# A change to a kernel

A Trainium2 kernel in Tile. Each change is traced through the code before it is run; then its result is given, and at the end why.

## The inputs

From the reference program:

~~~python
D_MODEL = 1024
BATCH = 1
SEQ = 512
DEPTH = 1
D_MIX = D_MODEL
CONV_W = D_MIX // 4
LRU_W = (D_MIX - CONV_W) // 2
GLA_V = D_MIX - CONV_W - LRU_W
CONV_K = 31
LRU_CONV_K = 4
LRU_BLOCKS = 6
LRU_BW = LRU_W // LRU_BLOCKS
LRU_C = 8.0
GLA_HEADS = 4
GLA_DV = GLA_V // GLA_HEADS
GLA_DK = GLA_DV // 2
GLA_RANK = 16
GLA_TAU = 16.0
GLA_CHUNK = 64
IN_WIDTH = 2 * CONV_W + 2 * LRU_W + 2 * GLA_HEADS * GLA_DK + GLA_V + GLA_RANK + GLA_V
N_GROUPS = 4
EXPERTS_PER_GROUP = 4
TOP_K = 2
D_EXPERT = D_MODEL // 2
EPS = 1e-6
DEPTH_2 = 2
GRID_W = 64
NA_HEADS = 8
NA_HEAD_DIM = 64
NA_WIN_ROWS = 8
NA_WIN_COLS = 16
NA_QCOL_BLOCK = NA_WIN_COLS
NA_KCOL_BLOCK = 2 * NA_WIN_COLS
SW_HEADS = 8
SW_KV_HEADS = 2
SW_HEAD_DIM = 64
SW_WINDOW = 128
SW_BLOCK = 128
REL_BUCKETS = 32
REL_MAX_DIST = 128
D_FF = 2816
N_BRANCHES = 2
NEG = -1e30
NA_WIDTH = NA_HEADS * NA_HEAD_DIM
SW_Q_WIDTH = SW_HEADS * SW_HEAD_DIM
SW_KV_WIDTH = SW_KV_HEADS * SW_HEAD_DIM
_drawn_inputs = setup_inputs
def setup_inputs(seed=0):
    out = dict(first_inputs(seed))
    for name, value in second_inputs(seed + 1).items():
        if name != "x":
            out[name + "_2"] = value
    return out
def setup_inputs(seed=0):
    import zlib
    import numpy as np
    out = dict(_drawn_inputs(seed))
    spreads = {}
    factors = {'g_mix': 6.214,
     'conv_dw_b': 7.455,
     'conv_ln_g': 8.0,
     'conv_ln_b': 8.0,
     'lru_conv_b': 6.082,
     'lru_b_a': 8.0,
     'lru_b_i': 8.0,
     'gla_b_gate': 8.0,
     'gla_norm_g': 8.0,
     'g_ffn': 5.124,
     'b_route_group': 8.0,
     'b_route_expert': 8.0,
     'mix_norm_2': 4.49,
     'b_gate_2': 8.0,
     'na_q_norm_2': 8.0,
     'na_k_norm_2': 8.0,
     'na_rpb_2': 5.418,
     'sw_q_norm_2': 8.0,
     'sw_k_norm_2': 8.0,
     'sw_sink_2': 8.0,
     't5_rel_table_2': 8.0}
    for name, (base, spread) in spreads.items():
        noise = np.random.default_rng([zlib.crc32(name.encode()), seed]).standard_normal(out[name].shape)
        drawn = base * np.exp(spread * noise) if base else spread * noise
        out[name] = __import__('jax').numpy.asarray(drawn.astype(out[name].dtype))
    for name, factor in factors.items():
        out[name] = (out[name] * factor).astype(out[name].dtype)
    return out
~~~

## The kernel

This version passes the check below. Parts that the changes do not touch are left out, as marked.

~~~python
import itertools
import math
from contextlib import ExitStack
import numpy as np
import concourse.bacc as bacc
import concourse.bass as bass
import concourse.tile as tile
from concourse import mybir
from concourse.bass_utils import run_bass_kernel_spmd
F32 = mybir.dt.float32
F32R = mybir.dt.float32r
I32 = mybir.dt.int32
AF = mybir.ActivationFunctionType
OP = mybir.AluOpType
# ... lines 15 to 17 left out
EPS = 1e-6
NEG = -1e30
P = 128
# ... lines 21 to 28 stand in the diff
def _ap(a, off, dims):
    return bass.AP(tensor=a.tensor, offset=a.offset + off, ap=[list(d) for d in dims])
class K:
    def __init__(self, ctx, tc, A):
        self.tc, self.nc, self.A = tc, tc.nc, A
        pool = lambda name, bufs, **kw: ctx.enter_context(tc.tile_pool(name=name, bufs=bufs, **kw))
        self.cpool = pool("const", 1)
# ... lines 36 to 42 left out
        self.ident = self.const([P, P], "ident")
        nc.gpsimd.memset(self.ident, 0.0)
        nc.gpsimd.affine_select(self.ident, self.ident, pattern=[[1, P]], compare_op=OP.not_equal,
                                fill=1.0, base=0, channel_multiplier=-1)
        self.ones_d = self.const([P, 1], "ones_d")
# ... lines 48 to 57 stand in the diff
    def const(self, shape, name, dt=F32):
        return self.cpool.tile(shape, dt, name=name, tag=name)
    def phase(self, ctx, name, tiles, raws=0):
        self.tpool = ctx.enter_context(self.tc.tile_pool(name=name, bufs=1, reuse_waits="tile"))
        self.tbufs, self.raws, self.nraw = tiles, raws, 0
        return self.tpool
    def t(self, dt=F32, name="t"):
        return self.tpool.tile([P, 512], dt, name=self.nm(name), tag="t", bufs=self.tbufs)
    def after(self, *ins):
        ctx = ExitStack()
        for i in ins:
            ctx.enter_context(self.tc.issue_after(i.ins))
        return ctx
    def xt(self, dt=F32):
        return self.xpool.tile([P, 512], dt, name=self.nm("x"), tag="x", bufs=13)
    def small(self, shape, name, dt=F32, bufs=4):
        return self.spool.tile(shape, dt, name=self.nm(name), tag=name, bufs=bufs)
    PS = {"mm": 2, "s": 2, "pt": 2, "o": 2}
    live = {}
    def free(self, tag, n=1):
        self.live[tag] -= n
    def ps(self, tag, held=False):
        if held:
            self.live[tag] = self.live.get(tag, 0) + 1
        return self.pspool.tile([P, 512], F32, name=self.nm(tag), tag=tag, bufs=self.PS[tag])
    def weights(self, src, width=2048):
        return self.convert(self.raw(src, width), width)
    def convert(self, raw, width=2048, parts=2):
        nc = self.nc
        hi = self.wpool.tile([P, 2048], F32R, name=self.nm("hi"), tag="hi", bufs=3)
        lo = self.wpool.tile([P, 2048], F32R, name=self.nm("lo"), tag="lo", bufs=3)
        for n in range(parts):
            c = slice(n * width // parts, (n + 1) * width // parts)
# ... lines 91 to 102 stand in the diff
        mm(out, lhsT=lhs[0], rhs=rhs[0], start=first, stop=False)
        mm(out, lhsT=lhs[0], rhs=rhs[1], start=False, stop=False)
        mm(out, lhsT=lhs[1], rhs=rhs[0], start=False, stop=last)
    def inv_sqrt(self, src, n, name, wide=None, scale=None, ready=False):
        v = self.nc.vector
        x, y, w = (self.small([P, n], name + c) for c in "xyw")
        if scale is None:
            scale = 1.0
        if n == 1:
            v.tensor_scalar(x, src, 0.5 * scale, 0.5 * EPS, op0=OP.mult, op1=OP.add)
            v.tensor_scalar(w.bitcast(I32), x.bitcast(I32), 1, None, op0=OP.logical_shift_right)
            v.tensor_scalar(y.bitcast(I32), w.bitcast(I32), -1.0, float(0x5F3759DF - 0x400000 - 2 ** 31), op0=OP.mult, op1=OP.add)
            for i in range(3):
                v.scalar_tensor_tensor(w, x, y, y, op0=OP.mult, op1=OP.mult)
                v.scalar_tensor_tensor(y, w, 1.5, y, op0=OP.subtract, op1=OP.mult)
            return y
        if ready:
            x = src
        else:
            v.tensor_scalar(x, src, scale, EPS, op0=OP.mult, op1=OP.add)
        v.tensor_scalar(w.bitcast(I32), x.bitcast(I32), 1, None, op0=OP.logical_shift_right)
        v.tensor_scalar(y.bitcast(I32), w.bitcast(I32), -1.0, float(0x5F3759DF), op0=OP.mult, op1=OP.add)
        for i in range(3):
            v.tensor_tensor(w, x, y, op=OP.mult)
            v.scalar_tensor_tensor(w, w, -0.5, y, op0=OP.mult, op1=OP.mult)
            if i == 2 and wide is not None:
                w, y = (a[:, :, None].to_broadcast(list(wide.shape)) for a in (w, y))
                v.scalar_tensor_tensor(wide, w, 1.5, y, op0=OP.add, op1=OP.mult)
                return wide
            v.scalar_tensor_tensor(y, w, 1.5, y, op0=OP.add, op1=OP.mult)
        return y
# ... lines 134 to 175 left out
def block2(k, x, l, out=None, first=None):
    nc, A = k.nc, k.A
    def operand(i, g, hi, lo):
        h, o = k.t(F32R, "xh"), k.t(F32R, "xl")
        nc.scalar.activation(h, x[i], AF.Identity, scale=g[:, i:i + 1])
        nc.vector.scalar_tensor_tensor(o, x[i], g[:, i:i + 1], h.bitcast(F32), op0=OP.mult, op1=OP.subtract)
        hi.append(h)
        lo.append(o)
    def norm_operands(g):
        hi, lo = [], []
        ssum = None
        for i in range(KT):
            operand(i, g, hi, lo)
            sq = k.t(name="sq")
            nc.gpsimd.tensor_tensor(sq, x[i], x[i], op=OP.mult)
            if ssum is not None:
                nc.gpsimd.tensor_tensor(sq, sq, ssum, op=OP.add)
            ssum = sq
        return hi, lo, ssum
    def spread(y):
# ... lines 196 to 202 stand in the diff
    def first_scale(squares):
        gained = k.t(name="sq")
# ... lines 205 to 212 left out
        ps = k.ps("pt")
        for j, a in enumerate((squares[-1], gained)):
# ... lines 215 to 217 left out
        nc.vector.tensor_scalar(both[:, 0:4], ps[:, 0:4], EPS, None, op0=OP.add)
# ... lines 219 to 224 left out
        ps = k.ps("pt")
# ... lines 226 to 230 left out
    def ffn(pre, final, first=None):
        gu, dn = A[pre + "_gu"], A[pre + "_dn"]
        ready = []
        if first:
            hi, lo, squares = [], [], []
            ready += first.head
            def arrive(i):
                operand(i, k.final_g2, hi, lo)
                sq = k.t(name="sq")
                nc.scalar.activation(sq, x[i], AF.Square)
                squares.append(sq)
            arrive(0)
            arrive(1)
        else:
            hi, lo, ssum = norm_operands(k.g2[pre][:, l])
            rs = row_scale(ssum)
        r = None
        todo = []
# ... lines 249 to 255 stand in the diff
            nc.scalar.copy(h, u)
            nc.vector.tensor_tensor(o, u, h.bitcast(F32), op=OP.subtract)
            hid.append((h, o))
        for half in range(2):
            hid = []
            for f in range(half * FH, (half + 1) * FH):
                whi, wlo = ready.pop(0) if ready else k.weights(gu[l, f])
                pg, pu = (k.ps("o"), k.ps("o")) if f == 2 else (k.ps("mm"), k.ps("s"))
                for i in range(KT):
# ... lines 265 to 267 left out
                    if first and f == 0:
# ... lines 269 to 287 left out
                if first and f == 2:
                    r1 = next(rs)
# ... lines 290 to 294 left out
            for d in range(KT):
# ... lines 296 to 300 left out
                y = k.xt()
# ... lines 302 to 307 left out
    def head_norm(ps, tag, r, gain, natural, done):
# ... lines 309 to 313 left out
        k.free(tag)
        sq = k.t(name="sq")
        nc.scalar.activation(sq, z, AF.Square)
# ... lines 317 to 335 stand in the diff
    def na_bias(h):
        raw = k.tpool.tile([P, 272], F32, name=k.nm("braw"), tag="braw", bufs=2)
        nc.gpsimd.dma_start(raw, k.na_src[l * 8 + h].rearrange("j r c n -> (j r c) n"))
        b = k.tpool.tile([P, 3, 4, 8, 8], F32, name=k.nm("bna"), tag="bna", bufs=2)
        for ty, off, order in ((0, 16, ((0, 4, 0),)), (1, 8, ((0, 1, 3), (1, 4, 0))), (2, 0, ((0, 4, 0),))):
            src = raw[:, off:off + 256].rearrange("p (r s c) -> p s r c", r=8, s=4)
            for s0, s1, g0 in order:
                m = k.na_mask[:, ty, s0:s1]
                nc.gpsimd.tensor_tensor(b[:, ty, s0:s1], src[:, g0:g0 + s1 - s0],
                                        m[:, :, None, :].to_broadcast([P, s1 - s0, 8, 8]), op=OP.add)
        return b.rearrange("p t s r c -> p t (s r c)")
    def transposed(grp, evac):
        pt = k.ps("pt", True)
        for a, src in enumerate(grp):
            nc.tensor.transpose(pt[:, P * a:P * a + P], src, k.ident)
# ... lines 351 to 355 left out
    def na_head(h, q, kk, vt, b, po, done):
# ... lines 357 to 359 left out
        for pair in range(2):
# ... lines 361 to 363 left out
            for c2 in range(2):
# ... lines 365 to 370 left out
                else:
                    g1, g2 = (4, 1) if cb == 1 else (6, 3)
# ... lines 373 to 410 left out
    def split(ps, view=None):
# ... lines 412 to 415 left out
        else:
            src = nat(ps)
# ... lines 418 to 420 left out
    def sw_head(hq, q, kk, vt, po, done):
# ... lines 422 to 444 left out
        nc.scalar.activation(sk, mx, AF.Exp, bias=sink)
# ... lines 446 to 453 left out
        for c0 in range(0, len(chunks), 4):
            grp = chunks[c0:c0 + 4]
            yield "pt", 1
            pT = transposed([pp[n][:, P * j:P * j + P] for n, _, j, _ in grp], c0 != 4)
            yield 0.5, 0.9
            for a, (n, kb, j, nj) in enumerate(grp):
                nc.tensor.matmul(po[half, P * n:P * n + P], lhsT=vt[:, P * kb + 64 * g:P * kb + 64 * g + 64],
                                 rhs=pT[:, P * a:P * a + P], start=j == 0, stop=j == nj - 1)
# ... lines 462 to 467 stand in the diff
        rs = row_scale(ssum)
        vt, ona, osw, gates = [], [None] * 4, [None] * 4, []
# ... lines 470 to 480 left out
        def heads(i, q, kk, vals, res, head, args, view):
# ... lines 482 to 484 left out
            def done():
                left[0] -= 1
                if not left[0]:
                    res[i] = split(po, view)
                    k.free("o")
            for a in args:
                yield from head(*a, po, done)
        def na_ready(i):
            if ("q", i) in st and ("k", i) in st:
                bias = [na_bias(h) for h in (2 * i, 2 * i + 1)]
                il.chain(heads(i, None, None, None, ona, na_head,
                               [(h, st["q", i], st["k", i], vt, b) for h, b in zip((2 * i, 2 * i + 1), bias)], None))
        def sw_ready(i):
            if ("sq", i) in st and "sk" in st and "sv" in st:
                il.chain(heads(i, None, None, None, osw, sw_head,
                               [(hq, st["sq", i], st["sk"], st["sv"]) for hq in (i, 4 + i)], "natural"))
        def put(key, ready):
# ... lines 502 to 507 stand in the diff
                if ("sq", i) in st and not st.get(("swd", i)) and "sk" in st and "sv" in st:
                    st["swd", i] = True
                    sw_ready(i)
        def values(vn):
            yield 0, 0.8
            yield "pt", 1
            pt = k.ps("pt", True)
            for n in range(4):
                nc.tensor.transpose(pt[:, P * n:P * n + P], vn[:, P * n:P * n + P], k.ident)
            vs = k.t(name="v")
            nc.scalar.copy(vs, pt)
            k.free("pt")
# ... lines 520 to 522 left out
        def fill():
# ... lines 524 to 555 left out
            for n in range(2, 17):
# ... lines 557 to 559 left out
                for j in range(2):
                    yield from proj(blk, j)
                    ps = st["ps"]
                    if n < 6:
                        i = n - 2
                        key, gain = (("q", i), k.na_qg) if j else (("k", i), k.na_kg)
# ... lines 566 to 614 left out
        for d in range(KT):
# ... lines 616 to 621 left out
            y = k.xt()
            nc.vector.scalar_tensor_tensor(y, ps, 0.5, x[d], op0=OP.mult, op1=OP.add)
            x[d] = y
    ffn("ffn1", False, first)
    mix()
    ffn("ffn2", out is not None)
def block2_consts(k, first):
    nc, A = k.nc, k.A
    k.g2 = {}
    for n in ("ffn1", "mix", "ffn2"):
        k.g2[n] = k.const([P, 2, KT], "g2" + n)
        nc.sync.dma_start(k.g2[n], A["g2_" + n])
    gf = first.v["g_final"]
    k.final_g2 = k.const([P, KT], "final_g2")
    nc.vector.tensor_tensor(k.final_g2, gf, k.g2["ffn1"][:, 0], op=OP.mult)
    k.final_sq = k.const([P, KT], "final_sq")
# ... lines 638 to 647 stand in the diff
    nc.sync.dma_start(k.hbgate, A["bgate2"])
    nc.vector.tensor_scalar(k.hbgate, k.hbgate, 0.5, None, op0=OP.mult)
    k.na_mask = k.const([P, 3, 4, 8], "na_mask")
    nc.sync.dma_start(k.na_mask, A["na_mask"])
    tab = k.const([32, 8], "t5tab")
# ... lines 653 to 657 left out
    ps = k.ps("pt")
# ... lines 659 to 661 left out
    line = k.dpool.tile([8, 512], F32, name="sw_vec", tag="sw_vec")
# ... lines 663 to 671 left out
class Block1:
    def __init__(self, k, ctx):
        self.k, self.nc, self.A = k, k.nc, k.A
# ... lines 675 to 678 left out
    def row(self, off, n):
        t = self.k.t(name="row")
        self.nc.gpsimd.dma_start(t[:, :n], _ap(self.A["rows"], off, [[0, P], [1, n]]))
        return t
    def mix(self):
        k, nc, A, v = self.k, self.nc, self.A, self.v
# ... lines 685 to 689 left out
    def _mix(self, pool):
        k, nc, A, v = self.k, self.nc, self.A, self.v
# ... lines 692 to 722 left out
            pt = k.ps("pt")
# ... lines 724 to 729 left out
        for i in range(KT):
            if i < 3:
                raw = k.raw(A["ada0"][i])
            else:
                raw = k.wpool.tile([P, 2048], F32R, name=k.nm("ada"), tag=("hi", "lo")[i % 2], bufs=3).bitcast(F32)
                nc.sync.dma_start(raw, A["ada0"][i])
            for q in range(4):
                src = raw[:, 512 * q:512 * q + 512]
# ... lines 738 to 749 left out
        hi, lo = [], []
# ... lines 751 to 789 left out
        def conv_norm():
            yield 0, 45.0
            yield "pt", 1
            pmn = k.ps("pt", True)
            for i in range(2):
                nc.tensor.matmul(pmn, lhsT=ones_c, rhs=us[i], start=i == 0, stop=i == 1)
            sq = []
            for i in range(2):
                nc.vector.tensor_tensor(us[i], us[i], pmn, op=OP.subtract)
                q = k.t(name="sq")
                nc.scalar.activation(q, us[i], AF.Square)
                sq.append(q)
            k.free("pt")
            yield 1.8, 2.5
            yield "pt", 1
            ps = k.ps("pt", True)
            for t in range(4):
                for i in range(2):
                    nc.tensor.matmul(ps[:, t:t + 1], lhsT=sq[i][:, P * t:P * t + P], rhs=ones_c[:, 0:1],
                                     start=i == 0, stop=i == 1)
            y = k.inv_sqrt(ps[:, :4], 4, "rs")
            k.free("pt")
            yield 1.8, 2.0
            yield "pt", 1
# ... lines 814 to 820 stand in the diff
                nc.scalar.activation(th, us[i], AF.Tanh, scale=lnh[:, i:i + 1], bias=lnh[:, 2 + i:3 + i])
                nc.vector.tensor_scalar(z, us[i], v["ln"][:, i:i + 1], v["ln"][:, 2 + i:3 + i], op0=OP.mult, op1=OP.add)
                nc.vector.scalar_tensor_tensor(z, th, 1.0, z, op0=OP.add, op1=OP.mult)
                mixed[i] = split2(z)
            k.free("pt")
            yield 0.9, 0
        c4 = k.const([P, 3], "c4")
# ... lines 828 to 830 left out
        nc.scalar.activation(e3, e3, AF.Exp)
# ... lines 832 to 916 left out
        def gla():
# ... lines 918 to 921 left out
                ps = k.ps("pt", True)
# ... lines 923 to 953 left out
            for h in range(4):
                p, hh = divmod(h, 2)
                rows = slice(64 * hh, 64 * hh + 64)
# ... lines 957 to 974 left out
                pt = k.ps("pt", True)
# ... lines 976 to 985 left out
            for p in range(2):
                yield "s", 2
                kv = [k.ps("s", True) for _ in range(2)]
                for t in range(4):
                    for par in range(2):
                        pr = slice(64 * par, 64 * par + 64)
                        for hh in range(2):
                            rows = slice(64 * hh, 64 * hh + 64)
# ... lines 994 to 998 left out
                for c in range(7):
                    for hh in range(2):
                        rows = slice(64 * hh, 64 * hh + 64)
                        e = slice(96 * hh, 96 * hh + 96)
                        src = kv[c % 2][rows, 96 * (c // 2):96 * (c // 2) + 96]
                        if c == 0:
                            nc.vector.tensor_copy(st[rows, 0, e], src)
                        else:
                            nc.vector.scalar_tensor_tensor(st[rows, c, e], st[rows, c - 1, e], dec[p][rows, c:c + 1],
                                                           src, op0=OP.mult, op1=OP.add)
# ... lines 1009 to 1013 left out
            for t in range(4):
# ... lines 1015 to 1026 left out
                o, sq = k.t(name="go"), k.t(name="sq")
# ... lines 1028 to 1044 left out
                pt = k.ps("pt", True)
# ... lines 1046 to 1068 left out
        W, WT = A["win_fm"], A["win_tm"]
# ... lines 1070 to 1092 left out
        def lru_in(b):
            blk = k.weights(W[4 + b])
# ... lines 1095 to 1103 left out
        with k.after(last_p):
            na_windows(k)
        def consts():
            block2_consts(k, self)
            yield 0
# ... lines 1109 to 1115 stand in the diff
            il.fill(parts[n] if ORDER.split().count(n) == 1 else step(parts[n]))
        il.run()
        self.mixed = mixed
    def ada_sum(self, ps, raw, kt, stop=True):
        self.nc.tensor.matmul(ps, lhsT=self.cact[:, kt:kt + 1].to_broadcast([P, P]), rhs=raw, start=kt == 0,
# ... lines 1121 to 1136 stand in the diff
                g = self.row(ROW_G_FFN + 512 * h, 512)
# ... lines 1138 to 1160 stand in the diff
        for j, n in enumerate(("g2", "sh2")):
            for h in range(2):
                nc.gpsimd.dma_start(line[j:j + 1, 512 * h:512 * h + 512], self.rows[n][h][0:1])
        cols = k.small([P, 2, KT], "cols", bufs=1)
        nc.gpsimd.dma_start(cols, _ap(line, 0, [[1, P], [D, 2], [P, KT]]))
        w, u = (k.t(name="wr2")[:, :160].rearrange("p (k n) -> p k n", n=20) for _ in range(2))
# ... lines 1167 to 1173 left out
        ps = k.ps("o", True)
        nc.tensor.matmul(ps[:, :20], lhsT=k.ones, rhs=shift, start=True, stop=True)
        nc.vector.tensor_tensor(self.brow, self.brow, ps[:, :20], op=OP.add)
        k.free("o")
        yield 0.2
    def out_first(self, mixed):
        k = self.k
# ... lines 1181 to 1195 stand in the diff
        self.k.mm3(ps, [a[:, tk] for a in z], [a[:, c] for a in self.out_blks[i // 4]], first, last)
    def out_project(self):
        k, nc, A, x, mixed, rows = self.k, self.nc, self.A, self.x, self.mixed, self.rows
        v = nc.vector
        ss = k.small([P, 8], "ss", bufs=2)
        self.hrows = k.dpool.tile([S, D], F32, name="moe_h", tag="moe_h")
# ... lines 1202 to 1208 stand in the diff
                nc.tensor.transpose(pt[:, P * i:P * i + P], x[t][h][:, P * i:P * i + P], k.ident)
            xT = k.t(name="hT")
# ... lines 1211 to 1218 left out
        def norm(t):
            s1 = k.small([P, 1], "s1")
            v.tensor_tensor(s1, ss[:, 2 * t:2 * t + 1], ss[:, 2 * t + 1:2 * t + 2], op=OP.add)
            return k.inv_sqrt(s1, 1, "r1", scale=1.0 / D)
        def store(t, h, z):
            nc.gpsimd.dma_start(self.hrows[P * t:P * t + P, 512 * h:512 * h + 512], z)
        todo, xT = [], []
# ... lines 1226 to 1250 left out
            v.tensor_tensor(m, ps, rows["gt1"][h], op=OP.mult)
# ... lines 1252 to 1263 left out
                        v.scalar_tensor_tensor(z[j], x[t][j], r, rows["g2"][j], op0=OP.mult, op1=OP.mult)
                        nc.gpsimd.tensor_tensor(z[j], z[j], rows["sh2"][j], op=OP.add)
# ... lines 1266 to 1273 left out
    def route(self):
        k, nc, A = self.k, self.nc, self.A
        v, lg = nc.vector, self.lg
        c1 = lambda n: k.small([P, 4], n, bufs=1)
        c16 = lambda n: k.small([P, 4, 4, 4], n, bufs=1)
        def spare(n):
# ... lines 1280 to 1284 left out
        above, same = (k.t(name="set")[:, :320].rearrange("p (s a b) -> p s a b", a=4, b=4) for _ in range(2))
        place = k.small([P, 4, 5, 4], "place", bufs=1)
        v.tensor_tensor(same, other, one, op=OP.is_equal)
        v.tensor_tensor(above, other, one, op=OP.is_gt)
        v.tensor_tensor(same, same, self.earlier[:, None, :, :].to_broadcast([P, 20, 4, 4]), op=OP.mult)
        v.tensor_tensor(above, above, same, op=OP.add)
# ... lines 1291 to 1322 left out
        self.index = self.tokens_of(self.rank)
        for _ in self.spare:
# ... lines 1325 to 1329 left out
        first = self.first[:, None, :].to_broadcast([P, 4, 16])
        v.tensor_tensor(tmp, eo, both(first), op=OP.mult)
# ... lines 1332 to 1355 left out
    def tokens_of(self, rank):
        k, nc = self.k, self.nc
        ps = k.ps("o")
# ... lines 1359 to 1363 left out
                nc.tensor.matmul(ps[:, :16], lhsT=sel[:, c], rhs=self.teo[:, j, t, :],
                                 start=j == 0 and t == 0, stop=j == 1 and t == 3)
# ... lines 1366 to 1374 stand in the diff
    def turn(self, rows):
        k, nc = self.k, self.nc
        xe = []
        for g in range(2):
            pt = k.ps("pt")
            for i in range(4):
                nc.tensor.transpose(pt[:, P * i:P * i + P], rows[:, 512 * g + P * i:512 * g + P * i + P], k.ident)
            h, o = k.t(F32R, "xh"), k.t(F32R, "xl")
            nc.scalar.copy(h, pt)
            nc.vector.tensor_tensor(o, pt, h.bitcast(F32), op=OP.subtract)
# ... lines 1385 to 1398 left out
    def down(self, g, weights, tags=("o", "o")):
        k, nc = self.k, self.nc
        pt = k.ps("pt")
        for f in range(4):
            nc.tensor.transpose(pt[:, P * f:P * f + P], g[:, P * f:P * f + P], k.ident)
        h, o = k.t(F32R, "hh"), k.t(F32R, "hl")
        nc.scalar.copy(h, pt)
        nc.vector.tensor_tensor(o, pt, h.bitcast(F32), op=OP.subtract)
        yield
        po = [k.ps(n) for n in tags]
        for f in range(4):
            fs = slice(P * f, P * f + P)
            for q in range(2):
                k.mm3(po[q], (h[:, fs], o[:, fs]), weights(), f == 0, f == 3)
            if f == 1:
# ... lines 1414 to 1420 stand in the diff
    def moe(self):
        with ExitStack() as ctx:
            self.k.phase(ctx, "moe", MT, MR)
            self._moe()
    def moe_consts(self):
        k, nc = self.k, self.nc
        self.before = k.const([P, P], "before")
        nc.gpsimd.affine_select(self.before, k.ones, pattern=[[1, P]], compare_op=OP.is_gt, fill=0.0, base=0,
                                channel_multiplier=-1)
        self.slots = k.const([P, P], "slots")
        nc.gpsimd.iota(self.slots, pattern=[[1, P]], base=0, channel_multiplier=0, allow_small_or_imprecise_dtypes=True)
        self.first = k.const([P, 16], "first")
        nc.gpsimd.iota(self.first, pattern=[[P, 16]], base=0, channel_multiplier=0, allow_small_or_imprecise_dtypes=True)
        self.tok = k.const([P, 4], "tok")
        nc.gpsimd.iota(self.tok, pattern=[[P, 4]], base=0, channel_multiplier=1, allow_small_or_imprecise_dtypes=True)
        self.earlier = k.const([P, 4, 4], "earlier")
        nc.gpsimd.affine_select(self.earlier, k.ones[:, :16].rearrange("p (a b) -> p a b", a=4), pattern=[[1, 4], [-1, 4]],
                                compare_op=OP.is_gt, fill=0.0, base=0, channel_multiplier=0)
        self.brow = k.const([P, 20], "brow")
        nc.gpsimd.dma_start(self.brow, _ap(self.A["rows"], ROW_ROUTE, [[0, P], [1, 20]]))
    def _moe(self):
        k, nc, W = self.k, self.nc, self.A["moe"]
        order = []
# ... lines 1444 to 1453 stand in the diff
        def stream():
            for n in range(len(order)):
                while len(ready) < 3 and raws:
                    convert()
                w = ready.pop(0)
                for j in range(4):
# ... lines 1460 to 1469 stand in the diff
        def store(e, po):
            nc.gpsimd.dma_start(self.y[e], self.rows_of(po))
        for e in range(14):
            rows[e + 2] = self.gather(self.index[:, e + 2:e + 3])
            g[e] = self.gate_up(xe.pop(e), weights)
            if e < NL:
                self.late_slots(e)
            xe[e + 1] = self.turn(rows.pop(e + 1))
            if e:
                *_, po = self.down(g.pop(e - 1), weights)
# ... lines 1480 to 1483 left out
        g[14] = self.gate_up(xe.pop(14), weights)
        xe[15] = self.turn(rows.pop(15))
# ... lines 1486 to 1489 left out
        next(d14)
        next(add)
        g[15] = self.gate_up(xe.pop(15), weights)
        d15 = self.down(g.pop(15), weights, ("mm", "s"))
        next(d14)
        next(d15)
        self.late_rows(0, next(d14))
        next(d15)
        self.head = [k.weights(self.A["ffn1_gu"][0, 0])]
        for _ in add:
            pass
        self.residual(next(d15))
    def late_slots(self, n):
        k, nc = self.k, self.nc
        e = 16 - NL + n
        def wide(cols):
# ... lines 1506 to 1512 stand in the diff
        nc.vector.tensor_scalar(o, rank, 1.0, self.tok[:, 0:1], op0=OP.subtract, op1=OP.is_equal)
        w, j = k.small([P, 1], "slotw", bufs=NL), k.t(name="slotw")
        nc.vector.tensor_tensor_reduce(j, wide(self.late_w), o.bitcast(F32), 1.0, 0.0, OP.mult, OP.add, w)
        self.late.append([o, w])
    natural = staticmethod(lambda a: a.rearrange("p (r g c) -> p r g c", g=8, r=8))
    grouped = staticmethod(lambda a: a.rearrange("p (g r c) -> p r g c", g=8, r=8))
    def late_rows(self, n, po):
        k, nc = self.k, self.nc
        for q in range(2):
            y, h, o = k.t(name="y"), k.t(F32R, "late"), k.t(F32R, "late")
            nc.vector.scalar_tensor_tensor(y, po[q], self.late[n][1], self.rows["gt2"][q], op0=OP.mult, op1=OP.mult)
            nc.scalar.copy(h, y)
            nc.vector.tensor_tensor(o, y, h.bitcast(F32), op=OP.subtract)
            self.late[n].append((h, o))
    def residual(self, po):
        k, nc = self.k, self.nc
        banks = []
        def late(i, n):
# ... lines 1531 to 1536 left out
                banks.append(k.ps(("pt", "o", "pt", "o", "mm", "s")[len(banks) % 6]))
# ... lines 1538 to 1553 left out
    def combine(self, rank, late=0):
# ... lines 1555 to 1557 left out
        slot, w, i, sloti = c8("slot"), c8("wk"), c8("in"), c8("sloti", I32)
        v.tensor_scalar(slot, rank, 0.0, float(P - 1), op0=OP.max, op1=OP.min)
        v.tensor_tensor(i, slot, rank, op=OP.is_equal)
        if late:
            v.scalar_tensor_tensor(i, self.ebase, float(P * (16 - late)), i, op0=OP.is_lt, op1=OP.mult)
        v.tensor_tensor(w, self.w, i, op=OP.mult)
        v.tensor_tensor(slot, slot, self.ebase, op=OP.add)
        v.tensor_tensor(slot, slot, i, op=OP.mult)
        v.tensor_copy(sloti, slot)
        y = self.y.rearrange("e p d -> (e p) d")
# ... lines 1568 to 1574 stand in the diff
            return both
        def add(t, both):
            for h in range(2):
                xt = self.x[t][h]
                c = slice(512 * h, 512 * h + 512)
                for j in range(2):
                    wt = w[:, 4 * j + t:4 * j + t + 1]
                    if h==0 and t<2:
                        nc.scalar.mul(both[j][:, c], both[j][:, c], wt)
# ... lines 1584 to 1590 stand in the diff
            add(t, got.pop(0))
            if t + ahead < 4:
                got.append(fetch(t + ahead))
            if t == 1:
                yield
    def more(self):
        k, nc, A, tc = self.k, self.nc, self.A, self.k.tc
        tab = k.dpool.tile([P, 16], I32, name="index", tag="index")
        more_y = k.dpool.tile([16, P, D], F32, name="more_y", tag="more_y")
        most = nc.values_load(self.most[0:1, 0:1], min_val=0, max_val=S)
        W = A["moe"]
        def weights(e):
            for b in range(6):
                for j in range(4):
                    raw, hi, lo = k.t(name="mraw"), k.t(F32R, "mhi"), k.t(F32R, "mlo")
                    nc.sync.dma_start(raw, W[bass.ds(e, 1), b].rearrange("o p n -> (o p) n")[:, 512 * j:512 * j + 512])
# ... lines 1607 to 1609 left out
        with tc.If(most > P):
            first, self.y = self.y, more_y
            for b in range(1, 4):
# ... lines 1613 to 1615 left out
                with tc.For_i(0, 16, 1) as e:
                    idx = k.small([P, 1], "idx1", I32, bufs=1)
# ... lines 1618 to 1656 left out
    slot = lambda c0, h, g: np.concatenate([c0 + 48 * h + ar(48), g])
# ... lines 1658 to 1667 left out
    for c0 in (1664, 2064):
# ... lines 1669 to 1719 left out
        blocks.append(np.stack([b.reshape(P, 2048) for b in bl]))
# ... lines 1721 to 1763 left out
        block2(k, x, 0, first=b)
        block2(k, x, 1, out)
def kernel(**inputs):
# ... lines 1767 to 1769 left out
    A = {n: nc.dram_tensor(f"in_{n}_dram", v.shape, mybir.dt.from_np(v.dtype), kind="ExternalInput").ap()
# ... lines 1771 to 1777 left out
~~~

## The check

Each version is built for the chip and then run in the instruction-level simulator with its race detector on. The run must end, and the outputs must be finite and agree with the reference within bounds. A version can fail by a data race, a semaphore race, a deadlock, NaN or inf, wrong values, a read of memory that it has not written, or a refusal by the build. The simulator fills memory that was never written with NaN and refuses most reads of bytes that still belong to an earlier tile. Tile gives a tile its slot at its first write; tiles of one tag take their slots in the order in which the code first writes them, while other ready work may be reordered; a deadlock over slots is found when the kernel is built. The race detector takes semaphore waits and drains, with what follows from them, as order. Queue order serves between TensorE's matmuls and transposes, except in the row-tile case below; on another engine it does not order a compute instruction's write after an earlier compute instruction's read, whatever the distance. It also counts as data races, when nothing orders them, two engines on one PSUM bank and 32-partition quadrant, reads included; two matmuls from different row tiles of one tiling mode into one bank and quadrant; and two Pool instructions in which different Q7 cores both read or both write the same 16 partitions, the cores being counted from each operand's start partition. A wait on an engine's compute instruction covers its earlier compute instructions. Most reads of SBUF or PSUM bytes last written under another tensor's name are refused, padding included.

## Change 1, to the kernel above

~~~diff
--- before.py
+++ after.py
@@ -21,8 +21,8 @@
 S = 512
 D = 1024
 KT = D // P
-MT, MR, MB = 19, 3, 8
-ORDER = "c0 q1 v l0 q0 r1 c1 r2 r2 r1 g r0 w l2 l1 r0 k r3 w o"
+MT, MR, MB = 19, 3, 7
+ORDER = "c0 q1 v l0 q0 r1 c1 r2 r2 r1 g r0 w l2 l1 r0 k w o"
 NL = 2
 FF = 22
 FH = 11
@@ -48,10 +48,12 @@
         nc.vector.memset(self.ones_d, 1.0 / D)
         self.ones = self.const([P, P], "ones")
         nc.gpsimd.memset(self.ones, 1.0)
-        self.head_ones = self.const([P, 2], "head_ones")
+        self.eps = self.const([P, 1], "eps")
+        nc.vector.memset(self.eps, EPS)
+        self.head_ones = self.const([P, P], "head_ones")
         nc.vector.memset(self.head_ones, 0.0)
         for i in range(2):
-            nc.vector.memset(self.head_ones[64 * i:64 * i + 64, i:i + 1], 1.0 / 64)
+            nc.vector.memset(self.head_ones[64 * i:64 * i + 64, 64 * i:64 * i + 64], 1.0 / 64)
     def nm(self, s):
         self.n += 1
         return f"{s}{self.n}"
@@ -91,12 +93,12 @@
             nc.scalar.copy(hi[:, c], raw[:, c])
             nc.vector.tensor_tensor(lo[:, c], raw[:, c], hi[:, c].bitcast(F32), op=OP.subtract)
         return hi, lo
-    def raw(self, src, width=2048):
+    def raw(self, src, width=2048, engine=None):
         n = self.nraw % (3 + self.raws)
         self.nraw += 1
         pool, bufs = (self.wpool, 3) if n < 3 else (self.tpool, self.raws)
         raw = pool.tile([P, 2048], F32, name=self.nm("raw"), tag="raw", bufs=bufs)
-        self.nc.sync.dma_start(raw[:, :width], src)
+        (engine or self.nc.sync).dma_start(raw[:, :width], src)
         return raw
     def mm3(self, out, lhs, rhs, first, last):
         mm = self.nc.tensor.matmul
@@ -196,7 +198,7 @@
         ps = k.ps("pt")
         for t in range(4):
             nc.tensor.matmul(ps[:, P * t:P * t + P], lhsT=y[:, t:t + 1].to_broadcast([P, P]), rhs=k.ident,
-                             start=True, stop=True)
+                             start=True, stop=True, is_transpose=True)
         r = k.t(name="r")
         nc.scalar.copy(r, ps)
         return r
@@ -249,7 +251,7 @@
         def evacuate(pg, pu, hid):
             g, u = k.t(name="g"), k.t(name="u")
             nc.vector.tensor_tensor(g, pg, r, op=OP.mult)
-            nc.scalar.activation(g, g, AF.Silu)
+            k.silu = nc.scalar.activation(g, g, AF.Silu)
             nc.vector.tensor_tensor(u, pu, r, op=OP.mult)
             nc.gpsimd.tensor_tensor(u, u, g, op=OP.mult)
             h, o = k.t(F32R, "hh"), k.t(F32R, "hl")
@@ -317,19 +319,17 @@
         yield 0, 1.6
         yield "pt", 1
         ms = k.ps("pt", True)
-        for t in range(4):
-            nc.tensor.matmul(ms[:, 2 * t:2 * t + 2], lhsT=sq[:, P * t:P * t + P], rhs=k.head_ones, start=True, stop=True)
-        k.inv_sqrt(ms[:, :8], 8, "hn", sq.rearrange("p (a b) -> p a b", b=64))
+        nc.tensor.matmul(ms, lhsT=k.head_ones, rhs=sq, start=True, stop=True)
+        y = k.t(name="hy")
+        nc.scalar.activation(y, ms, AF.Ln, bias=k.eps)
+        nc.scalar.activation(y, y, AF.Exp, scale=-0.5)
+        nc.scalar.activation(sq, y, AF.Square)
+        nc.vector.scalar_tensor_tensor(sq, ms, EPS, sq, op0=OP.add, op1=OP.mult)
         k.free("pt")
-        yield 0.9, 2.6
-        yield "pt", 1
-        ms = k.ps("pt", True)
-        for t in range(4):
-            nc.tensor.matmul(ms[:, P * t:P * t + P], lhsT=sq[:, P * t:P * t + P], rhs=k.ident, start=True, stop=True)
-        nc.vector.scalar_tensor_tensor(z, z, gain, ms, op0=OP.mult, op1=OP.mult)
-        k.free("pt")
-        yield 0.9, 1.0
-        done(z)
+        nc.vector.scalar_tensor_tensor(sq, sq, 3.0, y, op0=OP.subtract, op1=OP.mult)
+        nc.vector.scalar_tensor_tensor(z, z, gain, sq, op0=OP.mult, op1=OP.mult)
+        yield 0.9, 0
+        yield from done(z)
     def softmax_tail(p, lo, hi, nmx, sm, col):
         nc.scalar.activation(p[:, lo:hi], p[:, lo:hi], AF.Exp, bias=nmx[:, col:col + 1],
                              accum_out=sm[:, col:col + 1])
@@ -462,6 +462,8 @@
             yield 0.9, 0
         done()
     def mix():
+        with k.after(k.silu):
+            nc.scalar.preload_act_table_set("natural_log_exp_and_others")
         hi, lo, ssum = norm_operands(k.g2["mix"][:, l])
         W = A["win2"]
         il = Interleave(k)
@@ -502,6 +504,7 @@
             def done(z):
                 st[key] = z
                 ready()
+                yield 0, 0
             return done
         def sw_all():
             for i in range(4):
@@ -638,10 +641,10 @@
     nc.vector.tensor_tensor(k.final_sq, gf, gf, op=OP.mult)
     hg = k.const([P, 8], "hg")
     nc.sync.dma_start(hg, A["head_gains"])
-    sc = k.const([P, 4], "hgs")
-    nc.vector.tensor_scalar(sc, hg[:, 0:4], 0.125, None, op0=OP.mult)
-    k.na_qg, k.sw_qg = sc[:, 0:2], sc[:, 2:4]
-    k.na_kg, k.sw_kg = hg[:, 4:6], hg[:, 6:8]
+    sc = k.const([P, 8], "hgs")
+    nc.vector.tensor_scalar(sc[:, 0:4], hg[:, 0:4], -0.5 * 0.125, None, op0=OP.mult)
+    nc.vector.tensor_scalar(sc[:, 4:8], hg[:, 4:8], -0.5, None, op0=OP.mult)
+    k.na_qg, k.sw_qg, k.na_kg, k.sw_kg = (sc[:, n:n + 2] for n in range(0, 8, 2))
     k.sink = k.const([P, 16], "sink")
     nc.sync.dma_start(k.sink, _ap(A["sink"], 0, [[0, P], [1, 16]]))
     k.hbgate = k.const([P, 32], "hbgate")
@@ -814,7 +817,7 @@
             ps = k.ps("pt", True)
             for t in range(4):
                 nc.tensor.matmul(ps[:, P * t:P * t + P], lhsT=y[:, t:t + 1].to_broadcast([P, P]), rhs=k.ident,
-                                 start=True, stop=True)
+                                 start=True, stop=True, is_transpose=True)
             for i in range(2):
                 nc.vector.tensor_tensor(us[i], us[i], ps, op=OP.mult)
                 th, z = k.t(name="th"), k.t(name="z")
@@ -1109,7 +1112,7 @@
         self.rows, self.cact = {}, cact
         parts = {"c0": conv(0), "c1": conv(1), "q0": qk_in(0), "q1": qk_in(1), "v": v_in(), "l0": lru_in(0),
                  "l1": lru_in(1), "l2": lru_in(2), "g": gates(), "k": consts(), "w": self.router(), "o": self.out_first(mixed)}
-        for i, n in enumerate(("gt1", "sh2", "g2", "gt2")):
+        for i, n in enumerate(("gt1", "sh2", "g2")):
             parts[f"r{i}"] = self.ada_row(n)
         step = lambda g: (yield next(g))
         for n in ORDER.split():
@@ -1121,16 +1124,16 @@
                               stop=stop and kt == KT - 1)
     def ada_row(self, name):
         k, nc, A = self.k, self.nc, self.A
-        s = ("gt1", "sh2", "g2", "gt2").index(name)
+        s = ("gt1", "sh2", "g2").index(name)
         self.rows[name] = []
-        for h in range(1 if name == "gt2" else 2):
+        for h in range(2):
             b = self.row((2 * s + h) * 512, 512)
             ps = k.ps("mm", True)
             for q in range(2):
                 raw = k.raw(A["ada1"][2 * s + h, q])
                 for i in range(4):
                     self.ada_sum(ps, raw[:, 512 * i:512 * i + 512], 4 * q + i)
-            o = k.xt() if name == "gt2" else k.t(name="mrow")
+            o = k.t(name="mrow")
             nc.vector.tensor_tensor(o, ps, b, op=OP.add)
             k.free("mm")
             if name == "g2":
@@ -1138,23 +1141,25 @@
                 nc.vector.scalar_tensor_tensor(o, o, 1.0, g, op0=OP.add, op1=OP.mult)
             self.rows[name].append(o)
             yield 7.0
-    def gt2_half(self):
-        k, nc, A = self.k, self.nc, self.A
-        ps, b = k.ps("s"), self.row(7 * 512, 512)
+    def gt2_half(self, h):
+        k, nc, src = self.k, self.nc, self.A["ada1"][6 + h]
+        ps, b = k.ps("s"), self.row((6 + h) * 512, 512)
         raws = []
-        for n in range(KT):
-            if n % 4 == 0:
+        for n in range(2):
+            if h:
                 raws += [k.t(name="ada") for _ in range(4)]
                 for i in range(4):
-                    nc.sync.dma_start(raws[n + i], A["ada1"][7, n // 4][:, 512 * i:512 * i + 512])
+                    nc.sync.dma_start(raws[4 * n + i], src[n][:, 512 * i:512 * i + 512])
+            else:
+                raw = k.raw(src[n])
+                raws += [raw[:, 512 * i:512 * i + 512] for i in range(4)]
         yield
         for n in range(KT):
             self.ada_sum(ps, raws[n], n)
-            if n == KT - 1:
-                o = k.xt()
-                nc.vector.tensor_tensor(o, ps, b, op=OP.add)
-                self.rows["gt2"].append(o)
-            yield
+            yield 0.86
+        o = k.xt()
+        nc.vector.tensor_tensor(o, ps, b, op=OP.add)
+        self.rows["gt2"].append(o)
     def router(self):
         k, nc = self.k, self.nc
         line = k.dpool.tile([2, D], F32, name="row2", tag="row2")
@@ -1181,15 +1186,20 @@
         self.out_blks = [k.weights(self.A["wout"][0, q]) for q in range(2)]
         self.out_ps = [k.ps("mm", True) for _ in range(2)]
         todo = list(range(KT))
+        self.rows["gt2"] = []
+        spare = self.gt2_half(0)
+        next(spare)
         while todo:
             i = next((i for i in todo if mixed[i]), None)
             if i is None:
-                yield None
+                yield next(spare, None)
                 continue
             todo.remove(i)
             for t, ps in enumerate(self.out_ps):
                 self.out_mm(ps, mixed[i], i, t, len(todo) == KT - 1, not todo)
             yield 1.3
+        for _ in spare:
+            pass
         k.free("mm", 2)
     def out_mm(self, ps, z, i, t, first, last):
         tk, c = slice(P * t, P * t + P), slice((i % 4) * 512, (i % 4 + 1) * 512)
@@ -1202,7 +1212,7 @@
         self.lg = k.small([P, 4, 20], "lg", bufs=1)
         part = k.small([P, 4, 20], "lgpart", bufs=1)
         pl = k.ps("o")
-        self.spare = self.gt2_half()
+        self.spare = self.gt2_half(1)
         def turned(t, h):
             pt = k.ps("pt")
             for i in range(4):
@@ -1366,9 +1376,11 @@
         idx = k.small([P, 16], "index", I32, bufs=4)
         nc.vector.tensor_copy(idx, ps[:, :16])
         return idx
-    def gather(self, idx):
-        k, nc = self.k, self.nc
-        rows = k.tpool.tile([P, D], F32, name=k.nm("xg"), tag="rows", bufs=MB)
+    def rows_tile(self, name, first=False):
+        return self.k.tpool.tile([P, D], F32, name=self.k.nm(name), tag="row1" if first else "rows", bufs=1 if first else MB)
+    def gather(self, idx, first=False):
+        nc = self.nc
+        rows = self.rows_tile("xg", first)
         nc.gpsimd.indirect_dma_start(out=rows, out_offset=None, in_=self.hrows,
                                      in_offset=bass.IndirectOffsetOnAxis(ap=idx, axis=0))
         return rows
@@ -1414,7 +1426,7 @@
                 yield
         yield po
     def rows_of(self, po):
-        y = self.k.tpool.tile([P, D], F32, name=self.k.nm("y"), tag="rows", bufs=MB)
+        y = self.rows_tile("y")
         for q in range(2):
             self.nc.vector.tensor_tensor(y[:, 512 * q:512 * q + 512], po[q], self.rows["gt2"][q], op=OP.mult)
         return y
@@ -1444,10 +1456,9 @@
         for e in range(17):
             order += [(e, b) for b in range(4) if e < 16] + [(e - 1, b) for b in (4, 5) if e]
         raws, ready = self.ahead, []
-        k.nraw = len(raws)
         todo = iter(order[len(raws):])
-        def load(n):
-            raws.extend(k.raw(W[b]) for b in itertools.islice(todo, n))
+        def load(n, engine=None):
+            raws.extend(k.raw(W[b], engine=engine) for b in itertools.islice(todo, n))
         def convert():
             ready.append(k.convert(raws.pop(0), parts=2))
             load(1)
@@ -1460,10 +1471,15 @@
                     yield [a[:, 512 * j:512 * j + 512] for a in w]
         weights = stream().__next__
         self.y = k.dpool.tile([16 - NL, P, D], F32, name="moe_y", tag="moe_y")
+        for _ in range(3):
+            ready.append(k.convert(raws.pop(0)))
+        k.nraw = 0
+        load(3)
+        load(1)
+        rows = {0: self.gather(self.index[:, :1], True)}
+        load(MR-1, nc.gpsimd)
         self.more()
-        load(MR)
-        convert()
-        rows = {e: self.gather(self.index[:, e:e + 1]) for e in range(2)}
+        rows[1] = self.gather(self.index[:, 1:2])
         xe, g = {0: self.turn(rows.pop(0))}, {}
         self.late, self.xT = [], []
         add = self.combine(self.rank, NL)
@@ -1506,7 +1522,7 @@
             ps = k.ps("pt")
             for t in range(4):
                 nc.tensor.matmul(ps[:, P * t:P * t + P], lhsT=cols[:, t, e:e + 1].to_broadcast([P, P]), rhs=k.ident,
-                                 start=True, stop=True)
+                                 start=True, stop=True, is_transpose=True)
             return ps
         rank = wide(self.late_rank)
         o = k.t(F32R, "slots")
@@ -1568,7 +1584,7 @@
         def fetch(t):
             both = []
             for j in range(2):
-                b = k.tpool.tile([P, D], F32, name=k.nm("yg"), tag="rows", bufs=MB)
+                b = self.rows_tile("yg", late and t == j == 0)
                 nc.gpsimd.indirect_dma_start(out=b, out_offset=None, in_=y, in_offset=bass.IndirectOffsetOnAxis(
                     ap=sloti[:, 4 * j + t:4 * j + t + 1], axis=0))
                 both.append(b)
@@ -1584,7 +1600,7 @@
                         nc.gpsimd.tensor_tensor(xt, xt, both[j][:, c], op=OP.add)
                     else:
                         v.scalar_tensor_tensor(xt, both[j][:, c], wt, xt, op0=OP.mult, op1=OP.add)
-        ahead = MB // 2 if late else 1
+        ahead = 4 if late else 1
         got = [fetch(t) for t in range(ahead)]
         yield
         for t in range(4):
~~~

### Trace

1. Inventory of the diff.
   - `MB` goes 8 to 7 and `r3` leaves `ORDER`.
   - `k.eps` [P,1] is new. `head_ones` grows from [P,2] to [P,P].
   - `raw` takes an issuing engine.
   - `spread`, `conv_norm` and `late_slots` add `is_transpose=True` on `pt` banks.
   - `k.silu` is recorded, and `mix` preloads an activation table behind it.
   - `head_norm` uses one matmul plus Ln/Exp and a new `t` tile `hy`. `done` becomes a generator.
   - The gains move into `hgs` [P,8] with factor -0.5.
   - `ada_row` loses `gt2`. `gt2_half(h)` takes both halves, half 0 inside `out_first` on tag `s`.
   - `gather`, `rows_of` and `fetch` go through `rows_tile`, with new tag `row1`, 1 buffer.
   - `_moe` reorders its conversions, loads, first gather and `more()`.

2. Space. In the moe pool, rows were 8 × 4096 = 32768 B; now 7 × 4096 + 1 × 4096 = 32768 B. Constants gain 504 B (`head_ones`), 4 B (`eps`) and 16 B (`hgs`). The `hn` smalls (3 tags × 4 buffers × 32 B = 384 B) disappear from the printed code. Growth is small before padding, and the full total cannot be formed.

3. Does `head_norm` compute the same value? `head_ones[64i:64i+64, 64i:64i+64] = 1/64` and zero elsewhere, so `ms[m, n]` is the mean square over the 64 partitions of m's head, already broadcast. M = 128 and N = 512 fill one bank. With x = ms + EPS, `y` = exp(-0.5 ln x). Then `sq` = y², `sq` = x·y², `sq` = (x·y² - 3)·y, and the last line multiplies by `gain`. With gain' = -0.5·gain this is gain·y·(1.5 - 0.5·x·y²), one Newton step. The sign is right, and the loose activation tables are corrected to second order. EPS keeps Ln's argument positive.

4. Gains: `for n in range(0, 8, 2)` gives columns 0:2, 2:4, 4:6, 6:8 to `na_qg`, `sw_qg`, `na_kg`, `sw_kg`. The old split was the same. Columns 0:4 get -0.0625 and 4:8 get -0.5, covering all eight before any read. How `head_norm` picks a column is left out.

5. Operands and banks. Two vector instructions take `ms` or `sq`, never two PSUM tensors. Ln reads PSUM and writes SBUF with a [P,1] bias written by `memset(self.eps, EPS)`. `k.free("pt")` stands after the last reader of `ms`. The scalar and vector reads of that bank are ordered by data (y, then sq), and Tile serializes same-bank pairs. The extra `hy` lives and dies inside one generator step, while `sq` no longer crosses a second yield. The `t` count of that phase is left out.

6. Does turning `done` into a generator lose a call? `yield from done(z)` runs `st[key] = z` and `ready()` before its `yield 0, 0`. The parameterless `done` in `heads` is a different function and is still called plainly. Callers in the omitted proj lines cannot be seen.

7. The table preload carries the name of the set the Trainium skill's ScalarE page lists as holding both exp and ln. Missing functions get a load from the compiler pass, so placement affects time only. `k.silu` is set by `ffn("ffn1")` before `mix()` in both layers. Whether the builder method exists is not shown.

8. `is_transpose` with a broadcast `lhsT` and `rhs=k.ident`: out[m, n] = y[n], what the plain product gave. Both operands and the output are fp32, so the 2-byte pair-writing hazard in the Trainium skill's PSUM page does not arise. Each 128-column slice is written once with nothing to accumulate.

9. `gt2_half(0)`: row offset 6·512 and `ada1[6]`, the old s = 3, h = 0 values. Two `k.raw` tiles give `raws[0..7]`; `ada_sum` starts at kt 0 and stops at kt 7. For h = 1, the destinations are `raws[4n+i]`: 0..3, then 4..7, as before. `self.rows["gt2"] = []` is set before the first half, and the trailing `for _ in spare` finishes it, so half 0 precedes half 1 in the list.
   Yields for h = 1: one bare plus eight, nine as before; `o` now comes after the ninth. `route`'s `for _ in self.spare` drains that. The printed readers of `gt2` are in the moe part, later.

10. Can `ps = k.ps("s")`, not held, lock against gla's `yield "s", 2`? Suppose gt2 has one bank, kv[0] the other, and kv[1] is third in order. kv[1] waits for gt2's release. That release needs the remaining `ada_sum`s (data already requested), `b` (whose DMA was issued earlier), and an `x` slot. None of these reads a kv result. The remaining matmuls are later in code but ready, and may be reordered ahead. No cycle appears. The extra holding of `b` in the `t` ring is one tile, as `ada_row` also held; the ring's count is omitted.

11. Fill protocol: `yield next(spare, None)` gives 0.86 or None, both kinds already yielded there. `ORDER` still has each of r0, r1, r2 twice, matching two yields each; each append precedes its yield.

12. `_moe` rings. Taking `self.ahead` as three (its fill is left out), three converts occupy the three `hi`/`lo` slots and free the three wpool raws. With `k.nraw = 0`, loads land at n = 0,1,2 (wpool), 3 (tpool) and 4,5 (tpool, Pool queue): six raws in flight. The stream finds `ready` at 3 and pops one. After its four slices it converts raw 0, then loads n = 6 % 6 = 0 into the slot just read. Middle and last trips keep the same rotation. A total of 93 loads leaves nraw % 6 = 3, so the head weight's raw sits in the moe pool; it is converted there and its hi/lo are in wpool. The Pool-queue copy is F32 to F32, a legal plain DMA.

13. Across `more()`: it uses `t` tiles and the `rows` tag, not `hi`, `lo` or, as far as printed, raws. Gather 0 sits in `row1` while `more` runs. In `more`, `late` is 0, so `rows_tile("yg", 0)` never asks for `row1`; otherwise its single slot would be occupied. That question closes on `late and t == j == 0`.

14. Final combine: `ahead` = 4 issues 8 fetches, one `row1` (t = j = 0) and seven `rows`, equal to MB = 7. `row1`'s former tile was read by `turn(rows.pop(0))` long before. `rows[15]` was turned before `next(add)`, and y tiles 14 and 15 bypass `rows_of` through the late path. Earlier y tiles free after their stores without needing a fetch. The ring holds.

15. Weighing: no printed line gives a wrong value, an unwritten read or an unordered access. The riskiest new access is the unheld `s` bank in `out_first`, whose accumulation spans gla's steps; it closes because its remaining work depends on nothing behind it. Residual doubt lies in omitted slot counts and the preload call. The forecast is a pass.

Verdict before the run: it passes the check (chance of passing: 77 in 100).

### Result

The version passed the check.

## Why change 1 passed

A near version deadlocked:

~~~text
DeadlockException: Deadlock detected!
Tile raw787_3625 (needed by I-3626, InstDMACopy from kernel.py::99) is waiting for a slot of tag 'raw' of pool 'w' (bufs=3); all of that tag's slots are held by raw745_3463, raw757_3495, raw760_3503.
Tile xg428_2415 (needed by I-2376, BassTileConditionalBlock from kernel.py::1618) is waiting for a slot of tag 'rows' of pool 'moe' (bufs=8); only 2 of that tag's slots are held (by xg420_2352, xg421_2356), but this control-flow block can't start until as many are free as its body uses.
[cut]
~~~

From that version to this one (the hunks that bear on the fault; 13 others are left out):

~~~diff
--- before.py
+++ after.py
@@ -22,5 +22,5 @@
 D = 1024
 KT = D // P
-MT, MR, MB = 19, 3, 8
+MT, MR, MB = 19, 3, 7
 ORDER = "c0 q1 v l0 q0 r1 c1 r2 r2 r1 g r0 w l2 l1 r0 k w o"
 NL = 2
@@ -1375,7 +1377,9 @@
         nc.vector.tensor_copy(idx, ps[:, :16])
         return idx
-    def gather(self, idx):
-        k, nc = self.k, self.nc
-        rows = k.tpool.tile([P, D], F32, name=k.nm("xg"), tag="rows", bufs=MB)
+    def rows_tile(self, name, first=False):
+        return self.k.tpool.tile([P, D], F32, name=self.k.nm(name), tag="row1" if first else "rows", bufs=1 if first else MB)
+    def gather(self, idx, first=False):
+        nc = self.nc
+        rows = self.rows_tile("xg", first)
         nc.gpsimd.indirect_dma_start(out=rows, out_offset=None, in_=self.hrows,
                                      in_offset=bass.IndirectOffsetOnAxis(ap=idx, axis=0))
@@ -1469,8 +1472,13 @@
         weights = stream().__next__
         self.y = k.dpool.tile([16 - NL, P, D], F32, name="moe_y", tag="moe_y")
-        rows = {e: self.gather(self.index[:, e:e + 1]) for e in range(2)}
+        for _ in range(3):
+            ready.append(k.convert(raws.pop(0)))
+        k.nraw = 0
+        load(3)
+        load(1)
+        rows = {0: self.gather(self.index[:, :1], True)}
+        load(MR-1, nc.gpsimd)
         self.more()
-        load(MR)
-        convert()
+        rows[1] = self.gather(self.index[:, 1:2])
         xe, g = {0: self.turn(rows.pop(0))}, {}
         self.late, self.xT = [], []
@@ -1577,5 +1585,5 @@
             both = []
             for j in range(2):
-                b = k.tpool.tile([P, D], F32, name=k.nm("yg"), tag="rows", bufs=MB)
+                b = self.rows_tile("yg", late and t == j == 0)
                 nc.gpsimd.indirect_dma_start(out=b, out_offset=None, in_=y, in_offset=bass.IndirectOffsetOnAxis(
                     ap=sloti[:, 4 * j + t:4 * j + t + 1], axis=0))
@@ -1593,5 +1601,5 @@
                     else:
                         v.scalar_tensor_tensor(xt, both[j][:, c], wt, xt, op0=OP.mult, op1=OP.add)
-        ahead = MB // 2 if late else 1
+        ahead = 4 if late else 1
         got = [fetch(t) for t in range(ahead)]
         yield
~~~

The place most easily broken is the hand-over around `self.more()`. The rule comes from the message: a control-flow block "can't start until as many are free as its body uses". The near version ran `rows = {e: self.gather(self.index[:, e:e + 1]) for e in range(2)}` before `self.more()`. Those two tiles, `xg420_2352` and `xg421_2356`, held `rows` slots, and their readers, the `turn` transposes, come after the block, which waited on their slots. Six of eight free slots were too few.

Here gather 0 takes tag `row1` through `self.gather(self.index[:, :1], True)`, and `rows[1] = self.gather(self.index[:, 1:2])` follows `self.more()`, so neither gather holds a `rows` slot at the block. `"yg", late and t == j == 0` keeps a `fetch` whose `late` is 0 off `row1`. The starting kernel was protected by gathering both after `self.more()`.

The `raw787_3625` line is likely a consequence. Here three converts precede the block, and `k.nraw = 0` sends the next loads into the slots they free. In the final combine, `ahead = 4` asks for eight tiles: one `row1` and seven `rows`, which `MB` = 7 covers.

On a chip. No chip run of this version is shown, and a pass in the simulator leaves that open.

The trace in hindsight. The forecast was right. Steps 13 and 14 decided it, and step 13 noted that gather 0 sits in `row1`. It never asked how many free `rows` slots the block needs, nor noted that gather 1 stays behind it.

Step 5 is false twice. "Two vector instructions take `ms` or `sq`": all three read `sq`, one of them also `ms`. "`sq` no longer crosses a second yield": it crosses two, `yield 0, 1.6` and `yield "pt", 1`.

Step 12 assumed three ahead raws, step 13 the body of `more`, and step 10 a ring count; all rest on left-out lines. The pass settles for this build and simulator the preload call, the `s` bank question and the omitted slot counts.

To carry over. When gathers or loads are moved ahead of a Tile control-flow block, list the tags its body allocates and check that the tiles of those tags still held by a reader placed after the block leave as many slots free as its body uses. Where none of the body's tiles holds a slot of the tag beforehand, as with `rows` here, free slots must cover what the body uses, up to the tag's `bufs`, not just one tile.
